# A change to a kernel

A Trainium2 kernel in raw Bass. Each change is traced through the code before it is run; then its result is given, and at the end why.

## The inputs

From the reference program:

~~~python
D_MODEL = 1024
BATCH = 1
SEQ = 256
DEPTH = 1
N_HEADS_A = 8
HEAD_DIM = 64
WIDTH_A = N_HEADS_A * HEAD_DIM
IDX_HEADS = 8
IDX_DIM = 64
TOPK_MAX = 256
N_HEADS_B = 8
WIDTH_B = N_HEADS_B * HEAD_DIM
N_BUCKETS = 32
MAX_DISTANCE = 128
PEER_HEADS = 8
N_KEYS = 128
N_EXPERTS = N_KEYS * N_KEYS
PEER_QDIM = 256
PEER_HALF = PEER_QDIM // 2
PEER_TOPK = 16
Q_BLOCK = 128
TOK_CHUNK = 128
EPS = 1e-6
IN_SPLIT_SIZES = (WIDTH_A, WIDTH_A, WIDTH_A,
                  IDX_HEADS * IDX_DIM, IDX_DIM, IDX_HEADS,
                  WIDTH_B, WIDTH_B, WIDTH_B,
                  D_MODEL, D_MODEL)
IN_WIDTH = 3 * WIDTH_A + IDX_HEADS * IDX_DIM + IDX_DIM + IDX_HEADS + 3 * WIDTH_B + 2 * D_MODEL
MEM_LEN = 256
CONV_CH = D_MODEL // 4
MOBA_WIDTH = D_MODEL // 2
N_MOBA_HEADS = MOBA_WIDTH // HEAD_DIM
GLA_WIDTH = D_MODEL // 4
N_GLA_HEADS = 4
GLA_DV = GLA_WIDTH // N_GLA_HEADS
GLA_DK = GLA_DV // 2
GLA_KEY_WIDTH = N_GLA_HEADS * GLA_DK
GLA_GATE_RANK = 16
GLA_CHUNK = 64
def setup_inputs(seed=0):
    out = dict(first_inputs(seed))
    for name, value in second_inputs(seed + 1).items():
        if name != "x":
            out[name + "_2"] = value
    return out
def setup_inputs(seed=0):
    import zlib
    import numpy as np
    out = dict(_drawn_inputs(seed))
    spreads = {}
    factors = {'b_ada': 3.869,
     'norm1_g': 3.13,
     'norm2_g': 2.907,
     'sc_conv_b_2': 6.102,
     'gla_b_gate_2': 8.0,
     'gla_norm_g_2': 4.015,
     'norm_xattn_g_2': 8.0,
     'norm_mem_g_2': 7.302,
     'ffn_conv_b_2': 23.552,
     'norm_ffn_g_2': 8.0}
    for name, (base, spread) in spreads.items():
        noise = np.random.default_rng([zlib.crc32(name.encode()), seed]).standard_normal(out[name].shape)
        drawn = base * np.exp(spread * noise) if base else spread * noise
        out[name] = __import__('jax').numpy.asarray(drawn.astype(out[name].dtype))
    for name, factor in factors.items():
        out[name] = (out[name] * factor).astype(out[name].dtype)
    return out
~~~

## The kernel

This version passes the check below. Parts that the changes do not touch are left out, as marked.

~~~python
import math
from contextlib import ExitStack
import numpy as np
import concourse.bass as bass
from concourse import mybir
from concourse.alu_op_type import AluOpType as ALU
ACT = mybir.ActivationFunctionType
F32 = mybir.dt.float32
U32 = mybir.dt.uint32
F32R = mybir.dt.float32r
AX = mybir.AxisListType.X
T = 256
# ... lines 13 to 19 left out
class Port:
# ... lines 21 to 23 left out
    def wait_ge(self, sem, v):
        if self.met.get(id(sem), 0) < v:
            self.e.wait_ge(sem, v)
            self.met[id(sem)] = v
class Tally:
    def __init__(self, sem):
        self.sem = sem
        self.n = 0
    def up(self, ins):
        ins.then_inc(self.sem, 1)
        self.n += 1
        return self.n
# ... lines 36 to 38 left out
    def start(self, steps):
        self.left.append(steps)
# ... lines 41 to 49 left out
def tri3(ap, n):
    return ap.rearrange("p (a b) -> p a b", a=n)
class Plan:
    def __init__(self):
        self.units = []
        self.part = {}
        self.at = {}
    def add(self, name, n, where, kind="split"):
# ... lines 58 to 64 left out
        turn, last, uses = {}, {}, {}
        self.slot, self.use, self.slot_prev = [0] * n, [0] * n, [None] * n
# ... lines 67 to 72 left out
    def buffers(self, ring_of, lead_of, late):
# ... lines 74 to 76 left out
        last, at, hi, raw = {}, {}, 0, 0
        order, newest, before = {}, None, ()
# ... lines 79 to 152 left out
def stream_plan():
    P = Plan()
    P.add("w_ada", 16, "far", "raw")
    for nm, k in [("w_qi", 4), ("w_ki", 1), ("w_wi", 1), ("w_qb", 4), ("w_kb", 4), ("w_vb", 4)]:
        P.add(nm, k, "far")
    for nm, k in [("w_qa", 4), ("w_ka", 4), ("w_va", 4), ("w_g", 16), ("w_pb", 4)]:
        for _ in range(k):
            P.add(nm, 1, "far")
            P.add("w_ada", 1, "far", "raw")
    P.add("w_pa", 4, "far")
    P.add("w_o", 8, "far")
    P.add("w_pq", 16, "four")
# ... lines 165 to 172 stand in the diff
    ring4, ring3, ring7 = tuple(range(4)), tuple(range(3)), tuple(range(7))
    def ring_of(i):
        return ring7 if i >= UP0 else ring3 if i >= PA0 else ring4
    def lead_of(i):
        return 0 if i < QI0 - 1 else 3 if i < PA0 else 2 if i < UP0 else 6
    P.buffers(ring_of, lead_of, {QI0 + 2: QI0 + 1})
    first = [P.at[nm, j] for nm in ("w_pq", "w2_xq", "w_up") for j in range(2)]
    XV0, O0, DN6 = P.at["w2_xv", 0], P.at["w2_o", 0], P.at["w_dn", 6]
# ... lines 181 to 185 left out
        if XV0 <= i < XV0 + 4:
            return i != XV0 + 2
        return (PQ0 <= i < U0 + TB0 and i % 2 == 0) or (i >= U0 + TB0 and i % 3 == 0)
    P.lows(on_pool)
    P.products(
        [("lin", "w_qi", 4, 8), ("one", "w_ki"), ("one", "w_wi"), ("lin", "w_qb", 4, 8), ("lin", "w_kb", 4, 8), ("nat", "w_vb", 512),
         ("lin", "w_qa", 4, 8), ("lin", "w_ka", 4, 8), ("nat", "w_va", 512), ("lin", "w_g", 16, 8), ("lin", "w_pb", 8, 4),
# ... lines 193 to 206 stand in the diff
    out, n = {}, 0
    for name, blocks in [e[:2] for e in EVAC] + [("w_up", 22)]:
        ring = RINGS.get(name, (0, 1))
        for p in range(blocks):
            out[name, p] = ring[n % len(ring)]
            n += 1
    return out
def attention_banks():
    out, n = {}, 0
    for it in range(4):
        out[16 + it, "s"], out[16 + it, "t"] = 4 + it, it % 2
    for i0, items in ((0, 8), (8, 8)):
        for s in range(items + 2):
            for it, what in ((s, "s"), (s - 2, "t")):
                if 0 <= it < items:
# ... lines 222 to 228 stand in the diff
SUMS = (8, 3, 3, 1, 3, 8, 3)
def square_row(q, k):
    return ROW[k % 4] if q in (0, 3, 5) or k == 0 else (3, 4, 0)[(k - 1) % 3]
def adds_before(q):
    return sum(ADDS[:q])
def sums_before(q):
    return sum(SUMS[:q])
# ... lines 236 to 250 left out
def build(nc, A, out, scratch, x_kept):
    with ExitStack() as ctx:
        V, S, G, TE, SP = nc.vector, nc.scalar, nc.gpsimd, nc.tensor, nc.sync
        P = stream_plan()
# ... lines 255 to 257 left out
        def sb(name, shape, dt=F32, where=ctx):
            return where.enter_context(nc.sbuf_tensor(name, shape, dt))
        def sem(name):
# ... lines 261 to 264 left out
        H = sb("H", [128, 2, 8, T], F32R)
# ... lines 266 to 271 left out
        banks = [ctx.enter_context(nc.psum_tensor(f"bank{i}", [128, 512], F32)) for i in range(8)]
# ... lines 273 to 280 left out
        with ExitStack() as ph:
# ... lines 282 to 284 left out
            rt = sb("rt", [128, 3, 256], where=ph)
        far2 = sb("far2", [128, 6, UNIT])
        with ExitStack() as ph:
# ... lines 288 to 290 left out
            sc_g = sb("sc_g", [128, 1792], where=ph)
# ... lines 292 to 295 left out
        def pieces(t, *sizes):
            at, got = 0, []
# ... lines 298 to 334 left out
        xkT, xv, bmm, mqT, mkT, mv, ccT, uT, ctmp, gqk, goT, gv, lrT, sc_b, gt = pieces(
# ... lines 336 to 339 left out
        uv = tri3(uT, 2)
# ... lines 341 to 349 left out
        def vec(name, j, n=1):
            o = VO[name] + j
            return vecs[:, o:o + n]
        slot_in = [sem(f"slot_in{i}") for i in range(13)]
        vecs_in, cst_in, x_in, oh_in, rb_in, sk_in, mem_in, bmm_in, wg_in, bg_in, gc_in = (
            sem(n) for n in ("vecs_in", "cst_in", "x_in", "oh_in", "rb_in", "sk_in", "mem_in", "bmm_in", "wg_in", "bg_in", "gc_in"))
        skew_out, skew_in, y_out = sem("skew_out"), sem("skew_in"), sem("y_out")
        hi_done, lo_v, lo_g, pe_done, ev_a, ev_v = (sem(n) for n in ("hi_done", "lo_v", "lo_g", "pe_done", "ev_a", "ev_v"))
        cond_done, ada_done, ada_sum, mod_done, mod_prep = (sem(n) for n in ("cond_done", "ada_done", "ada_sum", "mod_done", "mod_prep"))
        sq_done, sq_add, sq_sum, rt_done, nw_done, r_done, n_t, n_hi, n_lo, n_keep = (
            sem(n) for n in ("sq_done", "sq_add", "sq_sum", "rt_done", "nw_done", "r_done", "n_t", "n_hi", "n_lo", "n_keep"))
        c_half, c_eps = sem("c_half"), sem("c_eps")
        gf_done, s2_sum, s2_cp, z_done, kp_done = (sem(n) for n in ("gf_done", "s2_sum", "s2_cp", "z_done", "kp_done"))
        b_rep, b_mm, b_cp = sem("b_rep"), sem("b_mm"), sem("b_cp")
        wi_t, wi_v, x_qk, x_rel, x_c, x_ws, x_af, x_md, x_ma, x_bm = (
            sem(n) for n in ("wi_t", "wi_v", "x_qk", "x_rel", "x_c", "x_ws", "x_af", "x_md", "x_ma", "x_bm"))
        k_qk, k_abs, k_e1, k_ln, k_min, k_lb, k_lm, k_m1, k_cum, k_suf, k_e2, k_m2, k_av, k_yh, k_yl = (
            sem(n) for n in ("k_qk", "k_abs", "k_e1", "k_ln", "k_min", "k_lb", "k_lm", "k_m1", "k_cum", "k_suf", "k_e2", "k_m2", "k_av", "k_yh", "k_yl"))
        a_qk, a_l, a_mx, a_ng, a_e, a_rc, a_sc, a_tr, a_pt, a_av, a_yh, a_yl = (
            sem(n) for n in ("a_qk", "a_l", "a_mx", "a_ng", "a_e", "a_rc", "a_sc", "a_tr", "a_pt", "a_av", "a_yh", "a_yl"))
        mg_sum, mg_hi, mg_lo, pk_mm, pk_s = (sem(n) for n in ("mg_sum", "mg_hi", "mg_lo", "pk_mm", "pk_s"))
# ... lines 371 to 374 left out
        g_p, g_a, g_v, g_g = sem("g_p"), sem("g_a"), sem("g_v"), sem("g_g")
        cv_z, cv_c, cv_hi, cv_lo = sem("cv_z"), sem("cv_c"), sem("cv_hi"), sem("cv_lo")
# ... lines 377 to 380 left out
        def evac(name, p):
            eng, n = EV[name, p]
            return (ev_a if eng == "A" else ev_v, n)
# ... lines 384 to 409 left out
        def tensor_program(t):
# ... lines 411 to 413 left out
            def mm(o, l, r, start, stop):
                return TE.matmul(o, l, r, start=start, stop=stop, skip_group_check=True)
# ... lines 416 to 440 left out
            def unit(name, conc=3):
                while U[st["pos"]][0] == "w_ada":
                    ada_unit()
                n = st["pos"]
                assert U[n][0] == name, (U[n], name)
                st["pos"] += 1
                jobs.step(conc)
                if P.lo_pool[n]:
                    t.wait_ge(lo_g, P.lo_no[n])
                else:
                    t.wait_ge(lo_v, P.lo_no[n])
                return buf(n)
            def lin(name, ncols, rhs, need, kt=8, conc=3, after_block=None, after_unit=None, both=False, order=range(8)):
                left = n = 0
                for p in range(ncols // 2):
                    b = None
                    if both and p == 0:
                        b = bank_of[name, p]
                        two = [unit(name, conc) for j in range(2)]
                        claim(b)
                        for k in order:
                            need(k)
                            for j, (wh, wl) in enumerate(two):
                                last = mm3(banks[b][:, j * T:(j + 1) * T], (wh[:, k * 128:(k + 1) * 128], wl[:, k * 128:(k + 1) * 128]), rhs(k),
                                           k == order[0] and j == 0, k == order[-1])
                                if k == order[-1]:
                                    last.then_inc(pe_done, 1)
                        freed[b] = evac(name, p) if name != "w_up" else (f_t2, 2)
                        if after_block:
                            after_block(p)
                        continue
                    for j in range(2):
                        for k in range(kt):
                            if left == 0:
                                wh, wl = unit(name, conc)
                                left = 8
                            if b is None:
                                b = bank_of[name, p]
                                claim(b)
                            o = (8 - left) * 128
                            left -= 1
                            need(k)
                            last = mm3(banks[b][:, j * T:(j + 1) * T], (wh[:, o:o + 128], wl[:, o:o + 128]), rhs(k), k == 0, k == kt - 1)
                            if left == 0 or (j == 1 and k == kt - 1):
                                last.then_inc(pe_done, 1)
                            if left == 0 and after_unit:
                                after_unit(n)
                                n += 1
                    freed[b] = (f_t2, 2 * p + 2) if name == "w_up" else evac("gated" if ("gated", p) in EV and name == "u" else name, p)
                    if after_block:
                        after_block(p)
# ... lines 492 to 520 left out
            hk, hkt = of(H), of_t(H)
# ... lines 522 to 612 left out
            mh = normed(0)
# ... lines 614 to 645 left out
            def stick_steps():
                yield
                yield
                for w in range(2):
# ... lines 650 to 673 left out
                    for p in range(2):
                        yb = 6 + p
                        claim(yb)
                        for i in (2 * p, 2 * p + 1):
# ... lines 678 to 683 left out
                            mm(o[:, 128:256], vb3[:, 1, 64 * h:64 * h + 64], z1[:, 256:384], False, True).then_inc(k_av, 1)
# ... lines 685 to 690 left out
            def need_a():
                t.wait_ge(*evac("w_qa", 1))
                t.wait_ge(*evac("w_ka", 1))
                t.wait_ge(*evac("w_va", 1))
# ... lines 695 to 700 left out
            lin("w_pb", 8, of(Yb), lambda k: t.wait_ge(k_yl, k + 1), kt=4)
# ... lines 702 to 704 left out
            lin("w_pa", 8, of(Ya), lambda k: t.wait_ge(a_yl, k + 1), kt=4)
            ada_total()
            lin("w_o", 8, hk, lambda k: t.wait_ge(mg_lo, k // 2 + 1))
            total(1)
            def key_scores(c):
                yield
                o = claim(c % 2)
                t.wait_ge(*evac("w_pq", c))
# ... lines 713 to 749 left out
            for i in range(128):
# ... lines 751 to 754 left out
                hi, lo = cf[i % 8]
# ... lines 756 to 807 left out
            for k in range(8):
                t.wait_ge(sq_done, 8 * 3 + k + 1)
                mm(banks[3][:, 0:T], gf2[:, k, :], rT[:, square_row(3, k), :], k == 0, k == 7).then_inc(s2_sum, 1)
# ... lines 811 to 818 left out
            mh = normed(3)
            lin("w2_mq", 4, hk, mh, both=True)
            lin("w2_mk", 4, hk, mh)
            lin_nat("w2_mv", hkt, mh, 512)
            def need_m():
                t.wait_ge(bmm_in, 16)
# ... lines 825 to 831 stand in the diff
                AT = sc_g[:, 0:1024].rearrange("p (h t c) -> p h t c", h=4, t=2)
                St = sc_g[:, 1024:1792].rearrange("p (c e) -> p c e", c=3)
                o = claim(6)
                t.wait_ge(*evac("w2_lr", 0))
                t.wait_ge(wg_in, 16)
                t.wait_ge(bg_in, 16)
                for tt in range(2):
                    o_ = o[:, tt * 128:(tt + 1) * 128]
                    mm(o_, lrT[0:16, tt * 128:(tt + 1) * 128], gt[0:16, 1280:1408], True, False)
# ... lines 841 to 846 stand in the diff
                for tt in range(2):
                    last = mm(o[:, tt * 128:(tt + 1) * 128], la[:, tt * 128:(tt + 1) * 128], tri64, True, True)
# ... lines 849 to 864 stand in the diff
                yield
                t.wait_ge(g_a, GA["ke"])
# ... lines 867 to 876 stand in the diff
                    b = 6 + pr
                    for tt in range(2):
                        for j in range(2):
                            h = 2 * pr + j
                            t.wait_ge(g_g, 2 * h + 2)
                            mm(banks[b][64 * j:64 * j + 64, tt * 128:(tt + 1) * 128], gv[:, tt * 256 + 64 * h:tt * 256 + 64 * h + 64],
                               AT[:, h, tt, :], tt == 0, False)
                    for c in range(1, 4):
                        last = mm(banks[b][:, c * 64:(c + 1) * 64], St[:, c - 1, pr * 128:(pr + 1) * 128], eb[:, c * 64:(c + 1) * 64], False, True)
                    last.then_inc(g_p, 1)
                yield
                t.wait_ge(g_a, GA["sq"])
                mm(banks[6][:, :], bd64, gt[:, 0:512], True, True).then_inc(g_p, 1)
# ... lines 890 to 900 stand in the diff
                    t.wait_ge(cv_lo, 1)
                elif k < 6:
                    t.wait_ge(a_yl, 4 + k - 1)
                else:
                    t.wait_ge(g_v, GV["lo"])
            lin("w2_o", 8, of(Ym), mixed, both=True, order=(2, 3, 4, 5, 0, 1, 6, 7))
# ... lines 907 to 910 left out
            lin("w2_xq", 2, hk, normed(4), both=True)
            def need_x():
                t.wait_ge(*evac("w2_xq", 0))
                t.wait_ge(*evac("w2_xk", 0))
                t.wait_ge(*evac("w2_xv", 0))
# ... lines 916 to 923 left out
            lin("w2_xo", 8, of(Ym), lambda k: t.wait_ge(a_yl, 8 + k + 1), kt=2, after_block=sum_behind)
# ... lines 925 to 927 left out
            lin("w_dn", 8, of(act_t), lambda k: t.wait_ge(f_lo, k + 1), kt=22)
            total(6)
            assert st["pos"] == len(U)
        def scalar_program(s):
            jobs = Jobs()
            st = {"pos": 0}
            def splits():
                for m in P.hi_at[st["pos"]]:
# ... lines 936 to 938 left out
                    if m >= UP0 and P.buf[m] >= 3:
                        s.wait_ge(ev_v, EV["w2_xo", 3][1])
                    S.copy(buf(m)[0], slots[P.slot[m]]).then_inc(hi_done, 1)
                st["pos"] += 1
            def unit(name, conc=3):
                while U[st["pos"]][0] == "w_ada":
                    splits()
                assert U[st["pos"]][0] == name, (U[st["pos"]], name)
                splits()
                jobs.step(conc)
            def units(name, n, conc=3):
                for _ in range(n):
                    unit(name, conc)
            def take_out(name, p):
                s.wait_ge(pe_done, P.block_no[name, p])
                return banks[bank_of[name, p]][:, :]
            def copy_out(name, p, dst, width=512, rows=128):
                S.copy(dst, take_out(name, p)[0:rows, 0:width]).then_inc(ev_a, 1)
            def lin_copy(name, ncols, dst):
                for p in range(ncols // 2):
                    units(name, 2)
                    copy_out(name, p, dst[:, p * 512:(p + 1) * 512])
# ... lines 961 to 1004 left out
            def norm_steps(i, shift=None):
                for j in range(8):
                    tmp, hi = rT[:, ROW[j % 4], :] if i else xs3[:, j, :], hi_of(i)[:, j, :]
                    s.wait_ge(n_t, 8 * i + j + 1)
                    if shift:
                        S.activation(hi, tmp, ACT.Identity, bias=shift(j)).then_inc(n_hi, 1)
                    else:
                        S.copy(hi, tmp).then_inc(n_hi, 1)
# ... lines 1013 to 1016 left out
            def attend(att, first_need):
# ... lines 1018 to 1032 left out
                def turned(it):
# ... lines 1034 to 1041 left out
                    S.copy(PT[:, :, 0:W], tri3(banks[att_bank[i0 + it, "t"]][:, :], 2)[:, :, 0:W]).then_inc(a_pt, 1)
# ... lines 1043 to 1105 left out
            def stick_steps():
# ... lines 1107 to 1109 left out
                for w in range(2):
# ... lines 1111 to 1130 left out
                    for p in range(2):
                        s.wait_ge(k_av, 4 * w + 2 * p + 2)
                        S.copy(Yb[:, 0, 2 * w + p, :], banks[6 + p][:, 0:256]).then_inc(k_yh, 1)
# ... lines 1134 to 1144 left out
            for c in range(8):
                units("w_g", 2)
                S.activation(sg[:, c * 512:(c + 1) * 512], take_out("w_g", c), ACT.Sigmoid).then_inc(ev_a, 1)
# ... lines 1148 to 1151 left out
            for c in range(4):
                unit("w_pa")
                s.wait_ge(mg_sum, c + 1)
                S.copy(flat(H[:, 0, 2 * c:2 * c + 2, :]), sg[:, c * 512:(c + 1) * 512]).then_inc(mg_hi, 1)
# ... lines 1156 to 1165 left out
            def key_scores(c):
                yield
                s.wait_ge(pk_mm, c + 1)
                S.copy(SC[:, :, 2 * c:2 * c + 2, :], banks[c % 2][:, :].rearrange("p (t j n) -> p t j n", t=2, j=2)).then_inc(pk_s, 1)
# ... lines 1170 to 1190 left out
            def take_u(c):
# ... lines 1192 to 1199 left out
                ins.then_inc(ev_a, 1)
# ... lines 1201 to 1209 left out
            def coef(i):
                s.wait_ge(t_out, 64)
                if ("gated", i // 2) in EV:
                    s.wait_ge(*evac("gated", i // 2))
                if i >= 8:
                    s.wait_ge(pe_done, P.unit_no[P.at["v", i - 8]])
                S.copy(cf[i % 8][0], P3[:, i, :]).then_inc(c_hi, 1)
# ... lines 1217 to 1236 left out
            for i in (1, 3):
                S.copy(fn[:, i * 512:(i + 1) * 512], banks[i][:, :]).then_inc(fn_a, 1)
# ... lines 1239 to 1242 left out
            unit("w2_xv")
# ... lines 1244 to 1249 left out
            unit("w2_xv")
            norm(3)
            s.wait_ge(r_done, 4)
            S.activation(rT[:, 1, :], banks[7][:, 0:T], ACT.Abs_reciprocal_sqrt, bias=eps).then_inc(rt_done, 1)
            copy_out("w2_xv", 0, xv)
            lin_copy("w2_mq", 4, mqT)
            lin_copy("w2_mk", 4, mkT)
            nat_copy("w2_mv", mv, 512)
# ... lines 1258 to 1268 stand in the diff
                s.wait_ge(g_p, 1)
                S.activation(la, banks[6][:, 0:256], ACT.Abs).then_inc(g_a, 1)
                s.wait_ge(g_a, 1)
                S.activation(la, la, ACT.Exp, scale=-1.0).then_inc(g_a, 1)
# ... lines 1273 to 1278 stand in the diff
                S.activation(eb, bT, ACT.Exp).then_inc(g_a, 1)
                S.activation(en, bT, ACT.Exp, scale=-1.0).then_inc(g_a, 1)
                for c in range(4):
                    S.activation(kend[:, c * 64:(c + 1) * 64], bT[:, c * 64:(c + 1) * 64], ACT.Exp, scale=-1.0,
                                 bias=bT[:, c * 64 + 63:c * 64 + 64]).then_inc(g_a, 1)
# ... lines 1284 to 1318 stand in the diff
                units("w2_o", 2)
                add(c)
            jobs.finish()
            unit("w2_xk")
            root(4)
            scaled = norm_steps(4)
            for _ in range(2):
                next(scaled)
            unit("w2_xk")
            for _ in scaled:
                pass
            copy_out("w2_xk", 0, xkT)
            lin_copy("w2_xq", 2, xqT)
# ... lines 1332 to 1334 left out
            for c in range(4):
                if c % 2 == 0:
                    unit("w2_xo")
                for i in (2 * c, 2 * c + 1):
                    s.wait_ge(ev_v, EV["w2_xo", c][1] - 1 + i % 2)
# ... lines 1340 to 1342 left out
            def ffn_steps(c):
# ... lines 1344 to 1346 left out
                S.activation(e, ftmp[:, c % 4, 0:256], ACT.Silu).then_inc(f_e, 1)
# ... lines 1348 to 1350 left out
                S.copy(act_t[:, 0, c, :], e).then_inc(f_hi, 1)
            for c in range(22):
# ... lines 1353 to 1356 left out
                for j in range(2):
                    i = 2 * c + j
                    S.activation(ftmp[:, c % 4, j * 256:(j + 1) * 256], o[:, j * T:(j + 1) * T], ACT.Identity, bias=vec("f_b", i),
                                 scale=vec("f_w", 88 + i)).then_inc(f_id, 1)
# ... lines 1361 to 1369 left out
        def vector_program(v):
            jobs = Jobs()
            st = {"pos": 0, "low": 0, "ada": 0, "sum": 0}
            def lows_until(n):
                while st["low"] < n:
                    for m in P.lo_at[st["low"]]:
                        if not P.lo_pool[m]:
                            hi, lo = buf(m)
                            v.wait_ge(hi_done, P.hi_no[m])
                            V.tensor_tensor(lo, slots[P.slot[m]], hi.bitcast(F32), ALU.subtract).then_inc(lo_v, 1)
# ... lines 1380 to 1383 left out
            def lows_ahead():
                lows_until(st["pos"] + 1)
            def mod_part(g):
# ... lines 1387 to 1390 left out
                V.tensor_tensor(mod[:, c:c + 8], o[:, 0:8], vec("b_ada", c, 8), ALU.add).then_inc(mod_done, 1)
# ... lines 1392 to 1413 left out
            def unit(name, conc=3):
                while U[st["pos"]][0] == "w_ada":
                    ada_unit()
                assert U[st["pos"]][0] == name, (U[st["pos"]], name)
                lows()
                jobs.step(conc)
            def units(name, n, conc=3):
                for _ in range(n):
                    unit(name, conc)
            def take_out(name, p):
                v.wait_ge(pe_done, P.block_no[name, p])
                return banks[bank_of[name, p]][:, :]
            nw = Tally(nw_done)
            def newton(y, ms, out, last, e=EPS):
                nw.up(V.scalar_tensor_tensor(out=out, in0=ms, scalar=e, in1=y, op0=ALU.add, op1=ALU.mult))
                v.wait_ge(nw.sem, nw.n)
                nw.up(V.tensor_tensor(out, out, y, ALU.mult))
                v.wait_ge(nw.sem, nw.n)
# ... lines 1432 to 1554 left out
            def index_steps():
                for tt in range(2):
# ... lines 1557 to 1565 left out
                    for h in range(1, 8):
                        v.wait_ge(xc.sem, xc.n)
                        ins = V.scalar_tensor_tensor(out=acc, in0=rel[:, h, :], scalar=sm[:, 48 + 8 * tt + h:49 + 8 * tt + h], in1=acc,
# ... lines 1569 to 1784 left out
            def gate(g):
# ... lines 1786 to 1789 left out
                v.wait_ge(*evac("u", n // 2 - 1))
                V.tensor_tensor(d[:, 0:n, :], o[:, 0:n, :], d[:, 0:n, :], ALU.mult)
                V.tensor_copy(d[:, n:128, :], o[:, n:128, :]).then_inc(t_out, 1)
            def take_gated(c):
                n = gated_before(c)
                o, d = tri3(banks[bank_of["u", c]][:, :], 2)[:, :, 0:n], P3[:, 2 * c:2 * c + 2, 0:n]
                v.wait_ge(*evac("u", c))
                v.wait_ge(t_out, n // 4)
                V.tensor_tensor(d, o, d, ALU.mult).then_inc(ev_v, 1)
            for n in range(128):
                unit("u")
                if n == TB0 - 2:
                    jobs.finish()
                    v.wait_ge(rt_m, 2)
                    V.tensor_scalar(cpn, rt[:, 1, :], -1.0, None, ALU.mult).then_inc(t_neg, 1)
# ... lines 1805 to 1811 left out
            def coef(i):
                hi, lo = cf[i % 8]
                v.wait_ge(c_hi, i + 1)
                V.tensor_tensor(lo, P3[:, i, :], hi.bitcast(F32), ALU.subtract).then_inc(c_lo, 1)
# ... lines 1816 to 1825 left out
            v.wait_ge(pe_done, P.unit_no[P.at["v", 127]])
# ... lines 1827 to 1838 left out
            def keep_steps():
# ... lines 1840 to 1844 left out
                keep(range(4), lambda j: vec("final_g", j))
                yield
                keep(range(4, 8), lambda j: vec("final_g", j))
            jobs.start(keep_steps())
            units("w2_mq", 4)
            units("w2_mk", 4)
# ... lines 1851 to 1857 stand in the diff
                gq, gk = gqk[:, 0:256], gqk[:, 256:512]
                oF, sqg = gt[:, 2048:2560], gt[:, 0:512]
                St = sc_g[:, 1024:1792].rearrange("p (c e) -> p c e", c=3)
                dec = sm[:, 120:124]
                hm2 = gt[:, 1664:1668].rearrange("p (h o) -> p h o", o=1).broadcast_to((128, 4, 64))
                v.wait_ge(g_p, 1)
                v.wait_ge(g_a, 1)
                V.tensor_scalar(bT, banks[6][:, 0:256], 0.0, None, ALU.min).then_inc(g_v, 1)
                v.wait_ge(g_v, 1)
                v.wait_ge(g_a, 3)
                V.tensor_tensor(la, bT, la, ALU.subtract).then_inc(g_v, 1)
                v.wait_ge(g_v, 2)
# ... lines 1870 to 1875 stand in the diff
                V.tensor_tensor(en, gk, en, ALU.mult).then_inc(g_v, 1)
# ... lines 1877 to 1888 stand in the diff
                                               op0=ALU.mult, op1=ALU.add).then_inc(g_v, 1)
# ... lines 1890 to 1899 stand in the diff
                v.wait_ge(g_v, GV["ms"])
                V.scalar_tensor_tensor(out=rr, in0=t_, scalar=3.0, in1=sqg, op0=ALU.subtract, op1=ALU.mult).then_inc(g_v, 1)
                v.wait_ge(g_v, 14)
                yield
                V.scalar_tensor_tensor(out=oF, in0=oF, scalar=vec("gla_norm_g", 0), in1=rr, op0=ALU.mult, op1=ALU.mult).then_inc(g_v, 1)
                v.wait_ge(g_v, 15)
# ... lines 1906 to 1938 stand in the diff
                units("w2_o", 2)
                residual("w2_o", c, take_out("w2_o", c))
            jobs.finish()
            unit("w2_xk")
            lows_ahead()
            root(4)
            scaled = norm_steps(4, xT, lambda j: vec("norm_xattn_g", j))
            for _ in range(4):
                next(scaled)
            unit("w2_xk")
            lows_ahead()
            for _ in scaled:
                pass
            units("w2_xq", 2)
            jobs.start(attend(ATT_X, lambda: None))
            jobs.finish()
            for c in range(4):
                if c % 2 == 0:
                    unit("w2_xo")
# ... lines 1958 to 1995 left out
        def gpsimd_program(g):
            jobs = Jobs()
            st = {"pos": 0}
            def units(n):
                for _ in range(n):
                    for m in P.lo_at[st["pos"]]:
                        if P.lo_pool[m]:
                            hi, lo = buf(m)
                            g.wait_ge(hi_done, P.hi_no[m])
                            G.tensor_tensor(lo, slots[P.slot[m]], hi.bitcast(F32), ALU.subtract).then_inc(lo_g, 1)
                    st["pos"] += 1
                    jobs.step()
# ... lines 2008 to 2020 left out
            def norm_steps(i):
                for j in range(8):
                    tmp = rT[:, ROW[j % 4], :]
                    both = MH if i == 2 else H
                    hi, lo = both[:, 0, j, :].bitcast(F32), both[:, 1, j, :]
                    g.wait_ge(n_hi, 8 * i + j + 1)
                    G.tensor_tensor(lo, tmp, hi, ALU.subtract).then_inc(n_lo, 1)
# ... lines 2028 to 2085 left out
            units(3 + 1)
            G.memset(uv[:, :, 0:2], 0.0).then_inc(cv_z, 1)
            adds(3)
            units(2)
            norm(3)
            units(sum(P.part[n] for n in ("w2_mq", "w2_mk", "w2_mv", "w2_lr", "w2_gk")) - 1)
            AT = sc_g[:, 0:1024].rearrange("p (h t c) -> p h t c", h=4, t=2)
# ... lines 2093 to 2107 stand in the diff
            all_units("w2_xk")
            norm(4)
            all_units("w2_xq")
            all_units("w2_xo")
            norm(5)
            units(len(U) - st["pos"])
            adds(6)
# ... lines 2115 to 2165 left out
    same = (p[:, None] // 64 == p[None, :] // 64) & (p[:, None] <= p[None, :])
# ... lines 2167 to 2189 left out
def lay_out(i):
    f = {k: np.asarray(v) for k, v in i.items()}
    A = {}
    w = f["w_in"][0]
    o = np.cumsum([0, 512, 512, 512, 512, 64, 8, 512, 512, 512, 1024, 1024])
    part = [w[:, o[n]:o[n + 1]] for n in range(11)]
# ... lines 2196 to 2213 left out
    A["w2_cb"], A["w2_cc"], A["w2_ch"] = (tiles(p2[n], 8, 2) for n in range(3))
    A["w2_mq"], A["w2_mk"], A["w2_mv"] = tiles(p2[3], 8, 2), tiles(p2[4], 8, 2), rows(p2[5], 512)
    A["w2_gk"] = tiles(np.concatenate([p2[6], p2[7]], 1), 8, 2)
    A["w2_gv"], A["w2_go"] = rows(p2[8], 256), tiles(p2[9], 8, 2)
    A["w2_lr"] = tiles(pad(p2[10], 128), 8, 1)
    A["w2_o"] = tiles(f["w_out_2"][0], 8, 2)
    A["w2_xq"] = tiles(f["xattn_wq_2"][0], 8, 2)
    kv = f["xattn_wkv_2"][0]
    A["w2_xk"], A["w2_xv"] = tiles(kv[:, 0:256], 8, 2), rows(kv[:, 256:512], 256)
    A["w2_xo"] = tiles(f["xattn_wo_2"][0], 2, 8)
# ... lines 2224 to 2226 left out
    A["w_up"] = tiles(ag(f["ffn_w_up_2"][0]), 8, 2)
# ... lines 2228 to 2254 left out
    A, feeds = {}, {}
    for name, a in arrays.items():
        A[name] = nc.dram_tensor(f"in_{name}", a.shape, mybir.dt.from_np(a.dtype), kind="ExternalInput").ap()
# ... lines 2258 to 2266 left out
~~~

## The check

Each version is built for the chip and then run in the instruction-level simulator with its race detector on. The run must end, and the outputs must be finite and agree with the reference within bounds. A version can fail by a data race, a semaphore race, a deadlock, NaN or inf, wrong values, a read of memory that it has not written, or a refusal by the build. The simulator fills memory that was never written with NaN and refuses most reads of bytes that still belong to an earlier tile.

## Change 1, to the kernel above

~~~diff
--- before.py
+++ after.py
@@ -165,8 +165,8 @@
     P.add("u", 128, "four")
     P.add("v", 128, "four")
     P.add("w2_xv", 2, "four")
-    for nm, k in [("w2_mq", 4), ("w2_mk", 4), ("w2_mv", 4), ("w2_lr", 1), ("w2_gk", 2), ("w2_gv", 2), ("w2_go", 2),
-                  ("w2_cc", 2), ("w2_ch", 2), ("w2_cb", 2), ("w2_o", 8), ("w2_xk", 2), ("w2_xq", 2), ("w2_xo", 2), ("w_up", 44), ("w_dn", 22)]:
+    for nm, k in [("w2_mq", 4), ("w2_mk", 4), ("w2_mv", 4), ("w2_lr", 1), ("w2_gk", 2), ("w2_gv", 2),
+                  ("w2_cc", 2), ("w2_ch", 2), ("w2_cb", 2), ("w2_go", 2), ("w2_o", 8), ("w2_xk", 2), ("w2_xq", 2), ("w2_xo", 2), ("w_up", 44), ("w_dn", 22)]:
         P.add(nm, k, "far2")
     P.slots({"far": range(7), "four": range(4), "far2": list(range(7, 13)) + list(range(4))})
     PQ0, U0, PA0, UP0, QI0 = P.at["w_pq", 0], P.at["u", 0], P.at["w_pa", 0], P.at["w_up", 0], P.at["w_qi", 0]
@@ -193,14 +193,14 @@
          ("lin", "w_pa", 8, 4), ("lin", "w_o", 8, 8), ("lin", "w_pq", 16, 8), ("lin", "u", 128, 8)]
         + [("one", "v")] * 128 + [("nat", "w2_xv", 256)]
         + [("lin", "w2_mq", 4, 8), ("lin", "w2_mk", 4, 8), ("nat", "w2_mv", 512), ("one", "w2_lr"), ("lin", "w2_gk", 2, 8),
-           ("nat", "w2_gv", 256), ("lin", "w2_go", 2, 8), ("lin", "w2_cc", 2, 8), ("lin", "w2_ch", 2, 8), ("lin", "w2_cb", 2, 8),
+           ("nat", "w2_gv", 256), ("lin", "w2_cc", 2, 8), ("lin", "w2_ch", 2, 8), ("lin", "w2_cb", 2, 8), ("lin", "w2_go", 2, 8),
            ("lin", "w2_o", 8, 8), ("lin", "w2_xk", 2, 8), ("lin", "w2_xq", 2, 8), ("lin", "w2_xo", 8, 2), ("lin", "w_up", 44, 8), ("lin", "w_dn", 8, 22)])
     return P
 EVAC = [("w_qi", 2, "A", 1), ("w_ki", 1, "A", 1), ("w_wi", 1, "A", 1), ("w_qb", 2, "A", 1), ("w_kb", 2, "A", 1), ("w_vb", 2, "A", 1),
         ("w_qa", 2, "A", 1), ("w_ka", 2, "A", 1), ("w_va", 2, "A", 1), ("w_g", 8, "A", 1), ("w_pb", 4, "V", 1), ("w_pa", 4, "V", 1),
         ("w_o", 4, "V", 2), ("w_pq", 8, "A", 1), ("u", 64, "A", 1), ("w2_xv", 1, "A", 1), ("fn", 4, "V", 2),
         ("w2_mq", 2, "A", 1), ("w2_mk", 2, "A", 1), ("w2_mv", 2, "A", 1), ("w2_lr", 1, "A", 1), ("w2_gk", 1, "A", 1), ("w2_gv", 2, "A", 1),
-        ("w2_go", 1, "A", 1), ("w2_cc", 1, "A", 1), ("w2_ch", 1, "V", 1), ("w2_cb", 1, "V", 1), ("w2_o", 4, "V", 2), ("w2_xk", 1, "A", 1), ("w2_xq", 1, "A", 1),
+        ("w2_cc", 1, "A", 1), ("w2_ch", 1, "V", 1), ("w2_cb", 1, "V", 1), ("w2_go", 1, "A", 1), ("w2_o", 4, "V", 2), ("w2_xk", 1, "A", 1), ("w2_xq", 1, "A", 1),
         ("w2_xo", 4, "V", 2), ("w_dn", 4, "V", 2)]
 RINGS = {"w_pq": (4, 5, 6), "u": (4, 5, 6, 7), "w2_xk": (4, 5), "w2_xv": (6,), "fn": (4, 5, 0, 1), "w_up": (0, 1, 2, 3), "w_dn": (4, 5)}
 def block_banks():
@@ -222,7 +222,7 @@
                     out[i0 + it, what] = 4 + n % 2
                     n += 1
     return out
-GA = dict(bT=4, dec=11, at=11, ke=16, o=16, sq=19)
+GA = dict(bT=4, dec=11, at=11, ke=14, o=14, sq=17, rt=18, hi=19)
 GV = dict(min=1, la=3, qk=6, S=7, ms=13, lo=17)
 ROW = (2, 3, 4, 0)
 ADDS = (0, 5, 5, 7, 5, 0, 5)
@@ -825,7 +825,6 @@
                 t.wait_ge(*evac("w2_mv", 1))
             jobs.start(attend(ATT_M, need_m))
             one("w2_lr", hk, mh)
-            lin("w2_gk", 2, hk, mh)
             def gla_steps():
                 eb, en, kend, keN = gt[:, 512:768], gt[:, 768:1024], gt[:, 1024:1280], gt[:, 1792:2048]
                 tri64, la = gt[:, 1536:1664], gt[:, 0:256]
@@ -841,6 +840,7 @@
                     last = mm(o_, ones[0:1, :], gt[0:1, 1408:1536], False, True)
                 last.then_inc(g_p, 1)
                 yield
+                yield
                 o = claim(7)
                 t.wait_ge(gc_in, 16)
                 t.wait_ge(g_v, GV["la"])
@@ -849,16 +849,17 @@
                 last.then_inc(g_p, 1)
                 yield
                 yield
+                yield
                 t.wait_ge(g_v, GV["qk"])
                 for h in range(4):
-                    if h >= 2:
-                        t.wait_ge(g_a, GA["at"] + h - 1)
-                    b = 6 + h % 2
                     for tt in range(2):
-                        last = mm(banks[b][:, tt * 128:(tt + 1) * 128], en[32 * h:32 * h + 32, tt * 128:(tt + 1) * 128],
+                        c = 256 * (h % 2) + tt * 128
+                        last = mm(banks[6 + h // 2][:, c:c + 128], en[32 * h:32 * h + 32, tt * 128:(tt + 1) * 128],
                                   eb[32 * h:32 * h + 32, tt * 128:(tt + 1) * 128], True, True)
-                    last.then_inc(g_p, 1)
-                t.wait_ge(g_a, GA["at"] + 3)
+                    if h % 2:
+                        last.then_inc(g_p, 1)
+                yield
+                t.wait_ge(g_a, GA["at"] + 1)
                 for tt in range(2):
                     last = TE.transpose(banks[6][:, tt * 128:(tt + 1) * 128], kend[:, tt * 128:(tt + 1) * 128], ident)
                 last.then_inc(g_p, 1)
@@ -867,10 +868,10 @@
                 t.wait_ge(*evac("w2_gv", 1))
                 for c in range(3):
                     r = slice(64 * (c % 2), 64 * (c % 2) + 64)
-                    if c == 2:
-                        t.wait_ge(g_v, GV["S"])
-                    mm(banks[7 - c % 2][:, 0:256], keN[r, (c // 2) * 128:(c // 2) * 128 + 128], gv[r, (c // 2) * 256:(c // 2) * 256 + 256],
+                    o = banks[7][:, c * 256:c * 256 + 256] if c < 2 else banks[6][:, 0:256]
+                    mm(o, keN[r, (c // 2) * 128:(c // 2) * 128 + 128], gv[r, (c // 2) * 256:(c // 2) * 256 + 256],
                        True, True).then_inc(g_p, 1)
+                yield
                 yield
                 for pr in range(2):
                     t.wait_ge(g_v, GV["S"] + 4)
@@ -890,11 +891,12 @@
                 freed[6] = (g_v, GV["ms"])
                 freed[7] = (g_a, GA["o"] + 2)
             jobs.start(gla_steps())
+            lin("w2_gk", 2, hk, mh)
             lin_nat("w2_gv", hkt, mh, 256)
-            lin("w2_go", 2, hk, mh)
             lin("w2_cc", 2, hk, mh)
             lin("w2_ch", 2, hk, mh)
             lin("w2_cb", 2, hk, mh)
+            lin("w2_go", 2, hk, mh)
             jobs.finish()
             def mixed(k):
                 if k < 2:
@@ -1258,11 +1260,9 @@
             jobs.start(attend(ATT_M, lambda: None))
             unit("w2_lr")
             copy_out("w2_lr", 0, lrT[0:16, :], T, 16)
-            lin_copy("w2_gk", 2, gqk)
             def gla_steps():
                 la, bT = gt[:, 0:256], gt[:, 256:512]
                 eb, en, kend, keN = gt[:, 512:768], gt[:, 768:1024], gt[:, 1024:1280], gt[:, 1792:2048]
-                AT = sc_g[:, 0:1024].rearrange("p (h t c) -> p h t c", h=4, t=2)
                 oF = gt[:, 2048:2560]
                 oT = tri3(oF, 2)
                 dec = sm[:, 120:124]
@@ -1273,6 +1273,7 @@
                 s.wait_ge(g_a, 2)
                 S.activation(la, la, ACT.Ln, bias=1.0).then_inc(g_a, 1)
                 yield
+                yield
                 s.wait_ge(g_p, 2)
                 S.copy(bT, banks[7][:, 0:256]).then_inc(g_a, 1)
                 s.wait_ge(g_a, GA["bT"])
@@ -1284,35 +1285,38 @@
                 S.activation(dec, bT[:, 63:256:64], ACT.Exp).then_inc(g_a, 1)
                 yield
                 yield
-                for h in range(4):
-                    s.wait_ge(g_p, 3 + h)
-                    S.copy(AT[:, h, :, :], banks[6 + h % 2][:, 0:256].rearrange("p (t c) -> p t c", t=2)).then_inc(g_a, 1)
-                s.wait_ge(g_p, 7)
+                yield
+                for i in range(2):
+                    s.wait_ge(g_p, 3 + i)
+                    S.copy(sc_g[:, i * 512:(i + 1) * 512], banks[6 + i][:, :]).then_inc(g_a, 1)
+                yield
+                s.wait_ge(g_p, 5)
                 S.copy(keN, banks[6][:, 0:256]).then_inc(g_a, 1)
                 yield
                 yield
+                yield
                 for pr in range(2):
-                    s.wait_ge(g_p, 11 + pr)
+                    s.wait_ge(g_p, 9 + pr)
                     S.copy(oT[:, pr, :], banks[6 + pr][:, 0:256]).then_inc(g_a, 1)
-                yield
                 s.wait_ge(g_a, GA["o"] + 2)
                 S.activation(gt[:, 0:512], oF, ACT.Square, scale=0.125).then_inc(g_a, 1)
                 yield
-                s.wait_ge(g_p, 13)
+                s.wait_ge(g_p, 11)
                 S.activation(gt[:, 0:512], banks[6][:, :], ACT.Abs_reciprocal_sqrt, bias=eps).then_inc(g_a, 1)
                 yield
                 yield
                 s.wait_ge(g_v, GV["lo"] - 1)
                 S.copy(flat(Ym[:, 0, 6:8, :]), oF).then_inc(g_a, 1)
             jobs.start(gla_steps())
+            lin_copy("w2_gk", 2, gqk)
             nat_copy("w2_gv", gv, 256)
-            units("w2_go", 2)
-            S.activation(goT, take_out("w2_go", 0), ACT.Silu).then_inc(ev_a, 1)
             lin_copy("w2_cc", 2, ccT)
             units("w2_ch", 2)
             units("w2_cb", 2)
             s.wait_ge(*evac("w2_cb", 0))
             S.copy(flat(Ym[:, 0, 0:2, :]), ctmp).then_inc(cv_hi, 1)
+            units("w2_go", 2)
+            S.activation(goT, take_out("w2_go", 0), ACT.Silu).then_inc(ev_a, 1)
             jobs.finish()
             add = squares(4, "w2_o")
             for c in range(4):
@@ -1851,7 +1855,6 @@
             units("w2_mv", 4)
             jobs.start(attend(ATT_M, lambda: v.wait_ge(bmm_in, 16)))
             unit("w2_lr")
-            units("w2_gk", 2)
             def gla_steps():
                 la, bT = gt[:, 0:256], gt[:, 256:512]
                 eb, en, kend = gt[:, 512:768], gt[:, 768:1024], gt[:, 1024:1280]
@@ -1870,6 +1873,7 @@
                 V.tensor_scalar(la, la, 1.0 / 16.0, None, ALU.mult).then_inc(g_v, 1)
                 yield
                 yield
+                yield
                 v.wait_ge(g_a, GA["dec"])
                 v.wait_ge(*evac("w2_gk", 0))
                 V.scalar_tensor_tensor(out=eb, in0=gq, scalar=32 ** -0.5, in1=eb, op0=ALU.mult, op1=ALU.mult).then_inc(g_v, 1)
@@ -1877,12 +1881,15 @@
                 V.tensor_tensor(kend, gk, kend, ALU.mult).then_inc(g_v, 1)
                 yield
                 yield
+                yield
+                yield
                 for c in range(3):
-                    v.wait_ge(g_p, 8 + c)
+                    v.wait_ge(g_p, max(6 + c, 7))
                     if c == 0:
                         v.wait_ge(gc_in, 16)
-                    V.tensor_tensor(St[:, c, :].rearrange("p (h e) -> p h e", h=4),
-                                    banks[7 - c % 2][:, 0:256].rearrange("p (h e) -> p h e", h=4), hm2, ALU.mult).then_inc(g_v, 1)
+                    o = banks[7][:, c * 256:c * 256 + 256] if c < 2 else banks[6][:, 0:256]
+                    V.tensor_tensor(St[:, c, :].rearrange("p (h e) -> p h e", h=4), o.rearrange("p (h e) -> p h e", h=4),
+                                    hm2, ALU.mult).then_inc(g_v, 1)
                     if c:
                         v.wait_ge(g_v, GV["S"] + 2 * c - 1)
                         V.scalar_tensor_tensor(out=St[:, c, :], in0=St[:, c - 1, :], scalar=dec[:, c:c + 1], in1=St[:, c, :],
@@ -1890,10 +1897,9 @@
                 yield
                 yield
                 yield
-                v.wait_ge(g_p, 13)
+                v.wait_ge(g_p, 11)
                 t_, rr = sc_g[:, 1024:1536], sc_g[:, 0:512]
-                yield
-                v.wait_ge(g_a, 20)
+                v.wait_ge(g_a, GA["rt"])
                 V.tensor_tensor(t_, sqg, sqg, ALU.mult).then_inc(g_v, 1)
                 v.wait_ge(g_v, 12)
                 V.scalar_tensor_tensor(out=t_, in0=banks[6][:, :], scalar=EPS, in1=t_, op0=ALU.add, op1=ALU.mult).then_inc(g_v, 1)
@@ -1906,33 +1912,38 @@
                 v.wait_ge(*evac("w2_go", 0))
                 V.tensor_tensor(oF, oF, goT, ALU.mult).then_inc(g_v, 1)
                 yield
-                v.wait_ge(g_a, 21)
+                v.wait_ge(g_a, GA["hi"])
                 V.tensor_tensor(flat(Ym[:, 1, 6:8, :]), oF, flat(Ym[:, 0, 6:8, :]).bitcast(F32), ALU.subtract).then_inc(g_v, 1)
             jobs.start(gla_steps())
+            units("w2_gk", 2)
             units("w2_gv", 2)
-            units("w2_go", 2)
             units("w2_cc", 2)
             units("w2_ch", 2)
             o = take_out("w2_ch", 0)
             v.wait_ge(*evac("w2_cc", 0))
             V.tensor_tensor(uv[:, :, 2:258], tri3(o[:, :], 2), tri3(ccT, 2), ALU.mult).then_inc(ev_v, 1)
+            cc = Tally(cv_c)
+            def conv_steps():
+                v.wait_ge(*evac("w2_ch", 0))
+                v.wait_ge(cv_z, 1)
+                for j in range(2):
+                    c_ = ctmp[:, j * 256:(j + 1) * 256]
+                    cc.up(V.tensor_scalar(c_, uv[:, j, 2:258], vec("sc_w", 4 + j), vec("sc_b", j), ALU.mult, ALU.add))
+                    for tap in (1, 0):
+                        v.wait_ge(cc.sem, cc.n)
+                        cc.up(V.scalar_tensor_tensor(out=c_, in0=uv[:, j, tap:tap + 256], scalar=vec("sc_w", 2 * tap + j), in1=c_,
+                                                     op0=ALU.mult, op1=ALU.add))
+                    yield
+            jobs.start(conv_steps())
             units("w2_cb", 2)
-            cc = Tally(cv_c)
-            v.wait_ge(*evac("w2_ch", 0))
-            v.wait_ge(cv_z, 1)
-            for j in range(2):
-                c_ = ctmp[:, j * 256:(j + 1) * 256]
-                cc.up(V.tensor_scalar(c_, uv[:, j, 2:258], vec("sc_w", 4 + j), vec("sc_b", j), ALU.mult, ALU.add))
-                for tap in (1, 0):
-                    v.wait_ge(cc.sem, cc.n)
-                    cc.up(V.scalar_tensor_tensor(out=c_, in0=uv[:, j, tap:tap + 256], scalar=vec("sc_w", 2 * tap + j), in1=c_,
-                                                 op0=ALU.mult, op1=ALU.add))
-            lows_ahead()
             v.wait_ge(cc.sem, cc.n)
             o = take_out("w2_cb", 0)
             V.tensor_tensor(ctmp, o[:, :], ctmp, ALU.mult).then_inc(ev_v, 1)
+            unit("w2_go")
             v.wait_ge(cv_hi, 1)
             V.tensor_tensor(flat(Ym[:, 1, 0:2, :]), ctmp, flat(Ym[:, 0, 0:2, :]).bitcast(F32), ALU.subtract).then_inc(cv_lo, 1)
+            unit("w2_go")
+            lows_ahead()
             jobs.finish()
             v.wait_ge(n_keep, 8)
             for c in range(4):
@@ -2093,15 +2104,16 @@
             def gla_steps():
                 yield
                 yield
+                yield
                 for h in range(4):
-                    g.wait_ge(g_a, GA["at"] + h + 1)
+                    g.wait_ge(g_a, GA["at"] + h // 2 + 1)
                     G.affine_select(out=AT[:, h, :, :], in_=AT[:, h, :, :], compare_op=ALU.is_ge, fill=0.0, base=0,
                                     pattern=[[0, 2], [1, 128]], channel_multiplier=-1).then_inc(g_g, 1)
                     g.wait_ge(g_g, 2 * h + 1)
                     G.affine_select(out=AT[:, h, :, 64:128], in_=AT[:, h, :, 64:128], compare_op=ALU.is_ge, fill=0.0, base=-64,
                                     pattern=[[0, 2], [0, 64]], channel_multiplier=1).then_inc(g_g, 1)
             jobs.start(gla_steps())
-            units(sum(P.part[n] for n in ("w2_gv", "w2_go", "w2_cc", "w2_ch", "w2_cb")))
+            units(sum(P.part[n] for n in ("w2_gv", "w2_cc", "w2_ch", "w2_cb", "w2_go")))
             jobs.finish()
             adds(4)
             all_units("w2_o")
~~~

### Trace

1. Hunks in order.
 - `stream_plan`, `P.products` and `EVAC` move w2_go after w2_cb.
 - `GA` becomes ke=14, o=14, sq=17, rt=18, hi=19.
 - TensorE: `gla_steps` starts before `lin("w2_gk")` and yields are added. The four AT products go two to a bank (6, then 7). The state products c=0,1 go to bank 7 and c=2 to bank 6. w2_go is last.
 - ScalarE: two 512-wide AT copies replace four, the g_p waits are renumbered, and the w2_go Silu comes last.
 - VectorE: the g_p waits are 7,7,8 and 11, the literals 20 and 21 become names, the conv becomes a job, and `lows_ahead` moves.
 - GpSimd: one more yield, and AT waits by `h // 2`.

2. Do the g_a counts fit? Abs, Exp and Ln give 1 to 3, bT 4, eb 5, en 6, four kend 7 to 10, dec 11. The AT copies give 12 and 13, keN 14, oT 15 and 16, Square 17, the root 18 and the last copy 19. `GA = dict(bT=4, dec=11, at=11, ke=14, o=14, sq=17, rt=18, hi=19)` matches each.

3. g_p: gate product 1, cumulative product 2, AT pairs 3 and 4, transposes 5, state products 6, 7 and 8, outputs 9 and 10, mean product 11. ScalarE waits on `3 + i`, 5, `9 + pr` and 11. VectorE waits on `max(6 + c, 7)`, which gives 7, 7, 8, then on 11. All agree.

4. g_v: min 1, subtract 2, scale 3, then eb, en and kend 4 to 6. The states give 7, 8, 9, 10 and 11, so the c=1 wait is 7+1=8 and the c=2 wait is 7+3=10. The tail gives 12 to 17. `t.wait_ge(g_v, GV["S"] + 4)` is 11, the final state. `GV` needs no change.

5. Is the AT layout right? Head h lands at column `256 * (h % 2) + tt * 128` of bank `6 + h // 2`. Copy i writes `sc_g[:, i * 512:(i + 1) * 512]`. For h=3, tt=1 this is bank 7 column 384, so sc_g column 896. The view (h t c) puts h=3, t=1 at 768+128=896. GpSimd waits on 12 for h=0,1 and on 13 for h=2,3, each covering its own head.

6. Can TensorE meet another engine in banks 6 or 7? The first AT copy reads bank 6 after g_p 3 while heads 2 and 3 write bank 7. The transposes enter bank 6 after `t.wait_ge(g_a, GA["at"] + 1)`, 12, when that copy is done; bank 7 may still be read, but it is another bank. State products start after g_a 14, which follows the bank 7 copy (13) and keN (14). VectorE's wait on 7 keeps it out of bank 7 until c=1 has finished. It reads bank 6 only after 8. Cross-engine order holds.

7. Does the new yield placement deadlock? Count segments at units gk1, gk2, gv1, gv2, cc1, cc2, ch1, ch2, cb1, cb2, go1, go2, taking one segment a step (`Jobs` is left out). TensorE has the gate product in segment 1, the cumulative product in 3, AT in 6, transposes in 7, states in 8, outputs in 10 and the mean in 11. ScalarE has 1, 3, 6, 7, 10 and 11 for its partners. VectorE has la in 1, qk in 4, states in 8, the tail in 11 and goT in 12. VectorE segment 4 needs g_a 11 (ScalarE segment 3) and the gk evacuation, issued after gk2. No producer lies behind its waiter.

8. VectorE segment 12 waits on `evac("w2_go", 0)` inside unit go2. That Silu needs TensorE's go2 product, and `lows()` comes before `jobs.step` in `unit`, so the low parts that VectorE itself makes for it are already issued when VectorE issues this wait. ScalarE has an empty segment 12 after its root. The exact body of `lows` is left out; nothing printed closes a cycle.

9. Conv job: are all six cc increments counted before `v.wait_ge(cc.sem, cc.n)`? Two cb units step the job twice, which runs j=0 and j=1, provided attend, gla and conv fit in conc=3. They are three. So cc.n is 6. ScalarE reads ctmp only after `evac("w2_cb", 0)`, and VectorE's subtract waits on `cv_hi`, issued before ScalarE's go units. The evacuation counts follow: ScalarE cc then go, VectorE ch then cb, as in `EVAC`.

10. Reuse: rr over `sc_g[:, 0:512]` and t_ over St are written after g_p 11. TensorE's queue puts this after the output products that read AT and St, and matmuls complete in issue order. That closes those overwrites.

11. What of TensorE against itself? Old code used `b = 6 + h % 2`: head 0 read rows 0-31 into bank 6 and head 1 rows 32-63 into bank 7. Head 2 entered bank 6 after `t.wait_ge(g_a, GA["at"] + h - 1)`, which needs head 0's copy to be done. The new h=0 uses `en[0:32]` and h=1 uses `en[32:64]`, and both write `banks[6 + h // 2]`, bank 6, columns 0-255 and 256-511, all four quadrants. Operand start partitions set the row tile, so these are row tiles 0 and 32. Nothing stands between them, and heads 2 and 3 repeat it in bank 7 at rows 64 and 96.

12. Does queue order close this? The Trainium skill's TensorE page says matmuls start and end in program order but run concurrently in different row tiles, starting about 4 ns apart. Its PSUM page says two row tiles may not access one bank at the same time, and that such writes raised the collision error at four or more columns. Each product here is 128 columns wide, so head 0's last and head 1's first overlap. Disjoint columns do not help, since the unit is bank × quadrant.

13. The state products repeat it. For c=0, `r` is 0:64, and for c=1 it is 64:128. Both now write bank 7, with no wait between. The old `banks[7 - c % 2]` put them in banks 7 and 6, and c=2 returned to bank 7 only after `GV["S"]`. The new c=2, rows 0:64 in bank 6, differs in bank from c=1 and is safe.

14. Are accumulation bits at fault? Every one of these products has start and stop True, so a later start clears bits but not finished data. Values would be right if the writes landed one after another.

15. Weighing: counts, layouts, cross-engine banks and step order hold. The one fault is that different row tiles write one PSUM bank with nothing ordering them, first at heads 0 and 1 in bank 6, then at heads 2 and 3 and at states 0 and 1 in bank 7. Whether the detector tells row tiles apart on one queue is not printed, which leaves real room for a pass. The forecast is a PSUM bank conflict between heads 0 and 1.

Verdict before the run: it fails with a data race (chance of passing: 48 in 100).

### Result

The version failed with a data race.

~~~text
PsumBankConflict: PSUM bank conflict (core 0): PE WRITE(bank6) and the earlier PE WRITE(bank6) both use PSUM bank 6, partitions 0-31, and nothing orders them: the earlier instruction is PE instruction #7391 and engine PE is only synchronized with PE instructions through #7353. PSUM collision: two Tensor Engine matmuls from different row tiles (stationary operands at SBUF partitions 0 and 32, tiling mode 32x128) write the same PSUM bank quadrant (partitions 0-127 and 0-127) without ordering. The PE array runs different row tiles of one tiling mode concurrently; on trn2 this is NRT error 1004 (PSUM_COLLISION) at 4 or more fp32 columns per matmul and silently wrong sums at 1-2 columns.
Prior Instruction I-9405 :  PE Matmult out=[dt.float32@bank6_set+128:[[512, 128], [1, 128]]] in=[dt.float32@PB_set+14212:[[16384, 32], [1, 128]], dt.float32@PB_set+14468:[[16384, 32], [1, 128]]] start_tensor_calc=True stop_tensor_calc=True tile_size=(32, 128) tile_position=(0, 0) 
Current Instruction I-9406 :  PE Matmult out=[dt.float32@bank6_set+256:[[512, 128], [1, 128]]] in=[dt.float32@PB_set+538372:[[16384, 32], [1, 128]], dt.float32@PB_set+538628:[[16384, 32], [1, 128]]] start_tensor_calc=True stop_tensor_calc=True tile_size=(32, 128) tile_position=(32, 0) 
~~~

## Trying a fix

Steps 11 to 13 found it. I-9405, `tile_position=(0, 0)`, is head 0's tt=1 product; I-9406, `(32, 0)`, is head 1's tt=0. PE is synchronized only through #7353, short of #7391. Each second row tile in a bank, state c=1 included, needs a completion wait.

~~~diff
--- before.py
+++ after.py
@@ -374,4 +374,5 @@
         c_hi, c_lo, fn_a, fn_v, fn_t = (sem(n) for n in ("c_hi", "c_lo", "fn_a", "fn_v", "fn_t"))
         g_p, g_a, g_v, g_g = sem("g_p"), sem("g_a"), sem("g_v"), sem("g_g")
+        g_r = sem("g_r")
         cv_z, cv_c, cv_hi, cv_lo = sem("cv_z"), sem("cv_c"), sem("cv_hi"), sem("cv_lo")
         f_id, f_t1, f_t2, f_e, f_x, f_hi, f_lo = (sem(n) for n in ("f_id", "f_t1", "f_t2", "f_e", "f_x", "f_hi", "f_lo"))
@@ -859,4 +860,7 @@
                     if h % 2:
                         last.then_inc(g_p, 1)
+                    else:
+                        last.then_inc(g_r, 1)
+                        t.wait_ge(g_r, h // 2 + 1)
                 yield
                 t.wait_ge(g_a, GA["at"] + 1)
@@ -869,4 +873,6 @@
                 for c in range(3):
                     r = slice(64 * (c % 2), 64 * (c % 2) + 64)
+                    if c == 1:
+                        t.wait_ge(g_p, 6)
                     o = banks[7][:, c * 256:c * 256 + 256] if c < 2 else banks[6][:, 0:256]
                     mm(o, keN[r, (c // 2) * 128:(c // 2) * 128 + 128], gv[r, (c // 2) * 256:(c // 2) * 256 + 256],
~~~

Heads 0 and 2 raise `g_r` to 1 and 2 on completion, and TensorE waits for each before the odd head enters the same bank. State c=0 raises `g_p` to 6 before c=1 starts. No existing count moves, and each wait follows its own increment in TensorE's queue, so neither can deadlock. The new risks are one more semaphore and a fault that this early stop hid, in the left-out `Jobs` or the moved convolution steps. Passing is the likelier outcome. Chance of passing: 85 in 100.

The patched version passed the check.

The run confirms the patched version as a whole; it was not run on a chip. The patch cures the fault: each wait orders two row tiles sharing a bank, and holds back nothing but TensorE's own queue behind it. The two-heads-per-bank layout and both 512-wide copies stay. It gives up the overlap of heads 0 and 1, heads 2 and 3, and states 0 and 1, and takes one more semaphore. The state wait was not tested alone, so its need is not proven by a run.

## Why change 1 failed

The deciding rule is in the message and in the Trainium skill's PSUM page: software must order writes from different row tiles of one tiling mode to one bank and quadrant. Before the change, `6 + h % 2` and `7 - c % 2` gave neighbouring row tiles different banks, and a bank was entered again only after its copy or state read had finished. A chip would be harmed too: at 128 columns the page gives error 1004. The failing version was not run on one.

The trace in hindsight. The forecast was right, and the 48 in 100 rested on the doubt in step 15 whether the detector separates row tiles on one queue; it does. Steps 2 to 5, 11 and 12 hold. Step 13's second place, states 0 and 1, was never reported, since the run stopped at the heads; the patched version orders both places. Steps 7 to 9 leaned on the left-out `Jobs` and `lows` bodies; the patched version ran to its end with the change's yields and convolution job unaltered, which bears out their verdict of no deadlock.

To carry over. When matmuls with fewer than 128 contraction rows are repacked into fewer PSUM banks, list each one's stationary start partition beside its bank. Two different row tiles of one tiling mode in one bank and quadrant need a wait between them that follows the first one's completion, directly or through another engine that waited for it, or an explicit drain, even on TensorE's own queue and at disjoint columns.
